# A change to a kernel

A Trainium2 kernel in raw Bass. Each change is traced through the code before it is run; then its result is given, and at the end why.

## The inputs

From the reference program:

~~~python
D_MODEL = 1024
BATCH = 1
SEQ = 512
DEPTH = 2
N_A = DEPTH // 2
N_B = DEPTH - N_A
POOL_WINDOWS = (2, 4, 8, 16)
POOL_GROUPS = len(POOL_WINDOWS)
GROUP_W = D_MODEL // POOL_GROUPS
MLA_HEADS = 8
QK_NOPE = 128
QK_ROPE = 64
V_HEAD = 128
Q_RANK = 768
KV_RANK = 256
ROPE_THETA = 10000.0
ATTN_SCALE = 1.0 / math.sqrt(QK_NOPE + QK_ROPE)
Q_BLOCK = 128
PEER_HEADS = 8
N_KEYS = 128
N_EXPERTS = N_KEYS * N_KEYS
PEER_TOPK = 16
PEER_DQ = 256
PEER_DHALF = PEER_DQ // 2
TOKEN_CHUNK = 128
PLE_DIM = 256
EPS = 1e-6
kernel_name = 'yoco_pool_mla_peer_ple_trunk'
_drawn_inputs = setup_inputs
def setup_inputs(seed: int = 0) -> dict:
    key = jax.random.key(seed)
    ks = jax.random.split(key, 24)
    f32 = jnp.float32
    def nrm(k, shape, fan_in):
        return jax.random.normal(k, shape, f32) * (fan_in ** -0.5)
    def gain(k, shape):
        return 1.0 + 0.02 * jax.random.normal(k, shape, f32)
    D = D_MODEL
    return {
        'x': jax.random.normal(ks[0], (BATCH, SEQ, D), f32),
        'p': jax.random.normal(ks[1], (DEPTH, BATCH, SEQ, PLE_DIM), f32),
        'positions': jax.random.randint(ks[2], (BATCH, 1), 0, 1024, jnp.int32) + jnp.arange(SEQ, dtype=jnp.int32)[None, :],
        'mix_norm': gain(ks[3], (DEPTH, D)),
        'ffn_norm': gain(ks[4], (DEPTH, D)),
        'pool_w': nrm(ks[5], (N_A, POOL_GROUPS, GROUP_W, GROUP_W), GROUP_W),
        'pool_scale': gain(ks[6], (N_A, D)),
        'kv_in_norm': gain(ks[7], (D,)),
        'w_dkv': nrm(ks[8], (D, KV_RANK + QK_ROPE), D),
        'kv_norm': gain(ks[9], (KV_RANK,)),
        'w_ukv': nrm(ks[10], (KV_RANK, MLA_HEADS * (QK_NOPE + V_HEAD)), KV_RANK),
        'w_dq': nrm(ks[11], (N_B, D, Q_RANK), D),
        'q_norm': gain(ks[12], (N_B, Q_RANK)),
        'w_uq': nrm(ks[13], (N_B, Q_RANK, MLA_HEADS * (QK_NOPE + QK_ROPE)), Q_RANK),
        'w_o': nrm(ks[14], (N_B, MLA_HEADS * V_HEAD, D), MLA_HEADS * V_HEAD),
        'peer_wq': nrm(ks[15], (DEPTH, D, PEER_HEADS * PEER_DQ), D),
        'peer_keys': nrm(ks[16], (DEPTH, PEER_HEADS, 2, N_KEYS, PEER_DHALF), PEER_DHALF),
        'peer_u': nrm(ks[17], (DEPTH, N_EXPERTS, D), D),
        'peer_v': nrm(ks[18], (DEPTH, N_EXPERTS, D), PEER_HEADS),
        'ple_norm': gain(ks[19], (DEPTH, D)),
        'ple_wg': nrm(ks[20], (DEPTH, D, D), D),
        'ple_wp': nrm(ks[21], (DEPTH, PLE_DIM, D), PLE_DIM),
        'final_norm': gain(ks[22], (D,)),
    }
def setup_inputs(seed=0):
    import zlib
    import numpy as np
    out = dict(_drawn_inputs(seed))
    spreads = {}
    factors = {'kv_in_norm': 8.0, 'kv_norm': 7.98, 'q_norm': 8.0, 'ple_norm': 7.437, 'final_norm': 2.819}
    for name, (base, spread) in spreads.items():
        noise = np.random.default_rng([zlib.crc32(name.encode()), seed]).standard_normal(out[name].shape)
        drawn = base * np.exp(spread * noise) if base else spread * noise
        out[name] = __import__('jax').numpy.asarray(drawn.astype(out[name].dtype))
    for name, factor in factors.items():
        out[name] = (out[name] * factor).astype(out[name].dtype)
    return out
~~~

## The kernel

This version passes the check below. Parts that the changes do not touch are left out, as marked.

~~~python
import numpy as np
import concourse.bass as bass
from concourse import mybir
from contextlib import ExitStack
F32 = mybir.dt.float32
BF16 = mybir.dt.bfloat16
I32 = mybir.dt.int32
U32 = mybir.dt.uint32
ALU = mybir.AluOpType
ACT = mybir.ActivationFunctionType
AX = mybir.AxisListType.X
P = 128
S, D, DEPTH = 512, 1024, 2
NC = S // P
DB = D // P
PAIRS = DEPTH * NC
WINDOWS = (2, 4, 8, 16)
GW = D // len(WINDOWS)
H, NOPE, ROPE, VH = 8, 128, 64, 128
HEAD_PAIRS = H // 2
HALF = ROPE // 2
QR, KVR = 768, 256
SCALE = 1.0 / float(np.sqrt(NOPE + ROPE))
PH, TOPK = 8, 16
KSEL = PH * TOPK
NEXP = P * P
PLE = 256
EPS = 1e-6
LOW = -3.0e38
RING = 2
PIECE = 2048
GROUP = 2
SLOTS = 9
DIAGS = 7
GATHERS = PAIRS * KSEL
LATE = 12
NEAR = 3 * D // 2
RANKED = 2
# ... lines 39 to 44 stand in the diff
FULL_ROWS, SHORT = 4, 4
FULL = FULL_ROWS * TOPK
CANDS = FULL + (TOPK - FULL_ROWS) * SHORT
G_KV, G_MIX1, G_PLE, G_CKV, G_Q = 0, DB, 2 * DB, 4 * DB, 4 * DB + KVR // P
G_MIX0 = G_Q + QR // P
G_FFN0 = G_MIX0 + DB
G_WIDTH = G_FFN0 + DB
# ... lines 52 to 67 left out
PLACED = [
# ... lines 69 to 146 left out
def incs(stage, g0, n):
    second = 1 if n == 2 else 0
    return {
        "pool": dict(normed=n, t_filled=n, t_copied=n, x_ready=n, pooled=n - 1, b_copied=0 if g0 else 1),
        "fnorm": dict(normed=n, hp_ready=n, t_filled=n if g0 else 2, t_copied=n if g0 else 2, gain_spread=1),
        **{name: dict(idx_ready=1) for name in RANKS},
        "latent": dict(normed=2 * n, hat_ready=n, t_filled=n + 1, t_copied=n + 1, m_copied=1, b_copied=1),
        "keys": dict(m_copied=2, b_copied=2),
        "dq": dict(normed=n, m_copied=1, b_copied=1, t_filled=n, t_copied=n),
        "uq": dict(m_copied=1, b_copied=1),
        "uqp": dict(m_copied=1, b_copied=1, t_filled=n, t_copied=n),
        "heads": dict(m_copied=2),
        "wo": dict(x_ready=n),
        "residual": dict(x_ready=1),
        "enorm": dict(normed=n, hat_ready=n, t_filled=n, t_copied=n),
# ... lines 162 to 168 stand in the diff
    }.get(stage, {})
def totals():
    count, at = {}, {}
    for st in SCHEDULE:
        at[st[:2]] = dict(count)
        for name, n in incs(*st).items():
            count[name] = count.get(name, 0) + n
    return at, count
AT, TOTAL = totals()
EMBED_GROUPS = [g0 for s, g0, n in SCHEDULE if s == "add"]
KEY_GROUPS = [g0 for i, (s, g0, n) in enumerate(SCHEDULE) if s == "asks0" and (g0 == 0 or any(
# ... lines 180 to 184 left out
def before(name, stage, g0):
    return AT[stage, g0].get(name, 0)
# ... lines 187 to 200 left out
    for (name, g0, i), n in PIECES.items():
        kept = [groups for kept_name, groups in KEPT if name == kept_name and g0 in groups and i < 4]
        held = HELD.get((name, i), ((), None, None))
        if kept or g0 in held[0]:
# ... lines 205 to 220 left out
def placed_parts(g):
    placed = [[] for _ in range(KSEL)]
    for name, g0, n, units in PLACED[g][0]:
        st = name, g0, n
        first = PARTS[st] - len(units)
        for i, unit in enumerate(units):
            placed[unit].append((st, first + i))
# ... lines 228 to 234 stand in the diff
def adds_on_dve(n):
    return DVE_DONE[n + 1]
def adds_on_pe(n):
    return n + 1 - DVE_DONE[n + 1]
def dots_and_adds():
    dots, adds, done, late = [], {}, 0, []
# ... lines 241 to 246 left out
    for n in range(GATHERS):
# ... lines 248 to 261 left out
def added_by(n):
    return ADDS[max(m for m in DVE_ADDED if m <= n)]
def run_between(stages, gather, close_pair=None):
    running, spread = {}, []
    def step():
        if spread:
            (stage, g0, n), part = spread[0]
            ended = next(running[stage, g0, n], "ended")
            if ended != STEP:
                assert part < PARTS[stage, g0, n] - 1 or ended == "ended", (stage, part)
                spread.clear()
# ... lines 273 to 277 left out
        stage, g0, n = st
# ... lines 279 to 299 left out
def trunk(nc, consts, pools, gcols, gains, positions, x, pT, uv, near, far, weights, keys, out):
    ctx = ExitStack()
    with ctx:
        def sb(name, shape, dt=F32):
            return ctx.enter_context(nc.sbuf_tensor(name, shape, dt))
        def sem(name):
            return ctx.enter_context(nc.semaphore(name))
        W2 = GROUP * P
        X = sb("X", [P, NC, D])
# ... lines 309 to 320 left out
        HP = sb("HP", [P, D])
        A = sb("A", [P, 2, D])
        TT = sb("TT", [P, DB, W2])
        TU = sb("TU", [P, DB, W2])
        SC = sb("SC", [P, PIECE])
# ... lines 326 to 332 left out
        slot = [sb(f"slot{i}", [P, 2 * D]) for i in range(SLOTS)]
        places = {"ring": ring, "slot": slot, "extra": extra, "KV": [KV[:, i * PIECE:(i + 1) * PIECE] for i in range(4)],
                  "KT": [KT[:, :, 2 * P:4 * P]]}
        diag = [sb(f"diag{i}", [P, P]) for i in range(DIAGS)]
# ... lines 337 to 340 left out
        gate = sb("gate", [P, RANKED, KSEL])
# ... lines 342 to 346 left out
        half_f = sb("half_f", [P, 2, KSEL])
        shifted = sb("shifted", [P, PH, TOPK])
        gsum = sb("gsum", [P, PH])
        grec = sb("grec", [P, PH])
        amax = sb("amax", [P, NC * H])
        nmax = sb("nmax", [P, NC * H])
        asum = sb("asum", [P, NC * H])
# ... lines 354 to 362 stand in the diff
        inv = cst[:, C_INV:C_INV + HALF]
        eps = cst[:, C_EPS:C_EPS + 1]
        def ps(name, width):
            return ctx.enter_context(nc.psum_tensor(name, [P, width], F32))
        acc = ps("acc", D)
        M = ps("M", D)
        T = ps("T", D)
        B = ps("B", D)
        MB = (M, B)
        blocks = "p (b t) -> p b t"
        sq_out = A[:, 1, D // 2:D].bitcast(BF16)
# ... lines 374 to 392 left out
        cst_loaded, cols_loaded = sem("cst_loaded"), sem("cols_loaded")
        rows_of_gains_loaded, scale_spread = sem("rows_of_gains_loaded"), sem("scale_spread")
        pools_loaded, positions_loaded, one_ready = sem("pools_loaded"), sem("positions_loaded"), sem("one_ready")
        zeros_ready, pe_warmed = sem("zeros_ready"), sem("pe_warmed")
        later_pools_loaded = sem("later_pools_loaded")
        half_pooled, half_ready = sem("half_pooled"), sem("half_ready")
        x_loaded = [sem(f"x_loaded{c}") for c in range(NC)]
        w_loaded = {"ring": [sem(f"ring_loaded{i}") for i in range(RING)],
                    "KV": [sem(f"kept_loaded{i}") for i in range(4)], "KT": [sem("held_loaded")],
                    "extra": [sem(f"extra_loaded{i}") for i in range(3)],
                    "slot": [sem(f"slot_loaded{i}") for i in range(SLOTS)]}
        keys_loaded = sem("keys_loaded")
        pt_loaded = sem("pt_loaded")
        gain_spread = sem("gain_spread")
        weights_used, last_embedded = sem("weights_used"), sem("last_embedded")
        normed = sem("normed")
        hat_ready, hp_ready, x_ready = sem("hat_ready"), sem("hp_ready"), sem("x_ready")
        t_filled = sem("t_filled")
        t_copied, m_copied, b_copied = sem("t_copied"), sem("m_copied"), sem("b_copied")
        squared, mixed, pooled = sem("squared"), sem("mixed"), sem("pooled")
        att_scored, att_maxed, att_exped = sem("att_scored"), sem("att_maxed"), sem("att_exped")
        att_normed, att_turned, att_copied, att_out = (sem("att_normed"), sem("att_turned"),
                                                       sem("att_copied"), sem("att_out"))
        gate_shifted, gate_exped = sem("gate_shifted"), sem("gate_exped")
        idx_ready, gate_ready = sem("idx_ready"), sem("gate_ready")
        rows_loaded = [sem(f"rows_loaded{i}") for i in range(SLOTS)]
        dotted_or_added, gelued, weighted = sem("dotted_or_added"), sem("gelued"), sem("weighted")
        diag_ready, pe_added = sem("diag_ready"), sem("pe_added")
        out_ready, out_stored = sem("out_ready"), sem("out_stored")
# ... lines 422 to 427 stand in the diff
        late_rows = ([ring[i // 4][:, 512 * (i % 4):512 * (i % 4) + 512] for i in range(4 * RING)] +
                     [SC[:, 512 * i:512 * i + 512] for i in range(4)])
        late_loaded = [sem(f"late_loaded{i}") for i in range(LATE)]
        def weight_of(n):
            late = n - (GATHERS - LATE)
            return best[:, 0, late:late + 1] if late >= 0 else w[:, n % SLOTS:n % SLOTS + 1]
        def used(name, g0, i):
            return PIECES[name, g0, i] + 1
        def norm_number(stage, g0, i=0):
            return before("normed", stage, g0) + i
        block = ctx.enter_context(nc.Block())
        @block.sync
        def _(sp):
            sp.dma_start(X[:, 0, :], x[0:P, :]).then_inc(x_loaded[0], 16)
# ... lines 442 to 446 left out
            for (name, g0, i), n in PIECES.items():
                if name == "ple_wp":
                    width, c = GROUP * P, g0 % NC
                    if groups:
                        sp.wait_ge(weights_used, last_wp)
                    if g0 < PAIRS - GROUP:
                        normed_by = "fnorm", g0 + GROUP
                        sp.wait_ge(t_filled, before("t_filled", *normed_by) + GROUP)
# ... lines 455 to 457 left out
                if had is not None and not there:
                    sp.wait_ge(weights_used, had + 1)
# ... lines 460 to 473 left out
                if n == FIRST_PIECES - 1:
                    sp.dma_start(KV[:, 4 * P:12 * P], pools[:, 4 * P:12 * P]).then_inc(later_pools_loaded, 16)
                    sp.dma_start(pos_i[:], positions).then_inc(positions_loaded, 16)
                    for c in range(1, NC):
                        sp.dma_start(X[:, c, :], x[c * P:(c + 1) * P, :]).then_inc(x_loaded[c], 16)
# ... lines 479 to 481 left out
        def _(pool):
            nc.gpsimd.memset(diag[0][:], 0.0).then_inc(zeros_ready, 1)
            nc.gpsimd.memset(rooted[:, :], 1.0).then_inc(one_ready, 1)
            for g in range(PAIRS):
                for k in range(KSEL):
                    if k in ranks_of(g):
                        pool.wait_ge(idx_ready, before("idx_ready", ranks_of(g)[k], g) + 1)
                    n, s = g * KSEL + k, (g * KSEL + k) % SLOTS
                    if n < SLOTS:
                        if s >= FIRST_SLOT:
                            pool.wait_ge(weights_used, s - FIRST_SLOT + 2)
                    elif on_dve(n - SLOTS):
                        pool.wait_ge(dotted_or_added, ADDS[n - SLOTS])
                    else:
                        pool.wait_ge(pe_added, adds_on_pe(n - SLOTS))
                    width = 2 * D if n < GATHERS - LATE else NEAR
                    nc.gpsimd.indirect_dma_start(
                        out=slot[s][:, 0:width], out_offset=None, in_=uv[g // NC] if n < GATHERS - LATE else near,
                        in_offset=bass.IndirectOffsetOnAxis(ap=idx[:, g % RANKED, k:k + 1], axis=0),
# ... lines 501 to 507 stand in the diff
                    in_offset=bass.IndirectOffsetOnAxis(ap=idx[:, (PAIRS - 1) % RANKED, k:k + 1], axis=0),
                ).then_inc(late_loaded[i], 16)
        @block.tensor
        def _(pe):
            def piece(name, g0, i):
                where, h, loads, _, _ = HOMES[PIECES[name, g0, i]]
                pe.wait_ge(w_loaded[where][h], 16 * (loads + 1))
                return places[where][h]
            def transposes(src, n, width=P, at=0):
                for b in range(n):
                    last = nc.tensor.transpose(T[0:width, at + b * P:at + (b + 1) * P],
                                               src[:, b * width:(b + 1) * width], ident)
                return last
# ... lines 521 to 526 left out
            def products(g0, n, name, pieces, lhsT, kb, cols, at=lambda i: i * 256):
                for i in pieces:
# ... lines 529 to 533 left out
                    last.then_inc(weights_used, 1)
# ... lines 535 to 538 left out
            def warm(times, dst=M, by=diag[0][:]):
                for _ in range(times):
                    last = nc.tensor.matmul(dst[:, 0:P], by, by, start=True, stop=True)
                return last
            def spread(dst, row):
                for half in range(2):
                    at = ROWS + 2 * row + half
# ... lines 546 to 549 left out
            def gain_stage(g, n):
                pe.wait_ge(m_copied, before("m_copied", "gain", g))
                spread(M, 3).then_inc(gain_spread, 1)
                yield
            def renorm_stage(g, n):
                pe.wait_ge(t_copied, before("t_copied", "renorm", g))
                spread(T, 1 + g // NC).then_inc(gain_spread, 1)
                yield
                yield
                pe.wait_ge(hp_ready, before("hp_ready", "renorm", g) + 1)
            def pool_stage(g0, n):
                if g0 == 0:
# ... lines 562 to 566 left out
                    spread(acc, 1).then_inc(gain_spread, 1)
                yield
                for i in range(n):
# ... lines 570 to 583 left out
                    last.then_inc(t_filled, 1)
# ... lines 585 to 601 left out
                    last.then_inc(pooled if i < n - 1 else weights_used, 1)
            def fnorm_stage(g0, n):
                if g0 == 0:
# ... lines 605 to 607 left out
                    for half in range(2):
                        pe.wait_ge((half_ready, x_ready)[half], 1)
                        transposes(X[:, 0, half * 512:half * 512 + 512], 4, at=half * 512).then_inc(t_filled, 1)
# ... lines 611 to 615 left out
                spread(M, 1 + g0 // NC).then_inc(gain_spread, 1)
# ... lines 617 to 621 left out
            def asks_stage(half, g0, n):
                stage, width = f"asks{half}", n * P
                lo = place_of(g0) * P
# ... lines 625 to 641 left out
                def scores(p):
# ... lines 643 to 648 left out
                    for i in range(n):
                        for e in range(2):
                            at = (p % 2) * 512 + (2 * i + e) * P
# ... lines 652 to 664 left out
            def latent_stage(g0, n):
                t0 = before("t_copied", "latent", g0)
# ... lines 667 to 705 left out
            def dq_stage(g0, n):
# ... lines 707 to 710 left out
                for i in range(n):
# ... lines 712 to 714 left out
                    transposes(A[:, i, :], QR // P).then_inc(t_filled, 1)
            def uq_stage(g0, n):
                pe.wait_ge(t_copied, before("t_copied", "uq", g0))
                wait_mb("uq", g0)
                for q in range(4):
                    wp = piece("w_uq_nope", g0, q)
                    for e in range(2):
                        if e:
                            yield STEP
                        at = (2 * (q % 2) + e) * W2
# ... lines 725 to 728 left out
                    last.then_inc(weights_used, 1)
                    yield
            def uqp_stage(g0, n):
# ... lines 732 to 735 left out
                for i in range(n):
# ... lines 737 to 739 left out
                    transposes(qpe[i], H, ROPE).then_inc(t_filled, 1)
# ... lines 741 to 789 left out
            def enorm_stage(g0, n):
                for i in range(n):
# ... lines 792 to 794 left out
                    transposes(A[:, i, :], DB).then_inc(t_filled, 1)
            def gates_stage(g0, n):
                pe.wait_ge(t_copied, before("t_copied", "gates", g0))
                wait_mb("gates", g0, n)
                for i in range(4):
# ... lines 800 to 804 left out
                    last.then_inc(weights_used, 1)
                    yield
            def half_product(ch, i, wp):
                half, k0 = i // 2, 4 * (i % 2)
                for k in range(4):
                    last = nc.tensor.matmul(MB[ch][:, half * 512:half * 512 + 512],
                                            TT[:, k0 + k, ch * P:(ch + 1) * P], wp[:, k * 512:k * 512 + 512],
                                            start=(k0 + k == 0), stop=(k0 + k == DB - 1))
                return last
            def wp_stage(g0, n):
                pe.wait_ge(b_copied, before("b_copied", "wp", g0))
                wp = piece("ple_wp", g0 - 1, 0)
                for half in range(2):
                    if half:
                        yield STEP
                    last = product(B[:, half * 512:half * 512 + 512], pt, 1, wp[:, half * 1024:half * 1024 + 1024],
                                   2, 512)
                last.then_inc(last_embedded, 1)
                yield
# ... lines 824 to 837 stand in the diff
                wait_mb("add", g0, n)
                wp = piece("ple_wp", g0, 0)
                for i in range(n):
                    if i:
                        yield STEP
                    for half in range(2):
                        last = product(MB[i][:, half * 512:half * 512 + 512], pt, i,
                                       wp[:, half * 1024:half * 1024 + 1024], 2, 512)
                last.then_inc(weights_used, 1)
                yield
            stages = dict(pool=pool_stage, fnorm=fnorm_stage, asks0=lambda g, n: asks_stage(0, g, n),
# ... lines 849 to 851 left out
                          gain=gain_stage, renorm=renorm_stage)
            def gather(n):
                if on_dve(n):
                    return
                g, k = divmod(n, KSEL)
                mine = [m for m in range(g * KSEL, (g + 1) * KSEL) if not on_dve(m)]
                if n == mine[0] and g:
                    pe.wait_ge(x_ready, before("x_ready", "residual", g - 1) + 1)
                s = n % SLOTS
                pe.wait_ge(diag_ready, adds_on_pe(n))
                whole = [m for m in mine if m < GATHERS - LATE]
                for half in range(2 if n in whole else 1):
# ... lines 864 to 870 stand in the diff
                if n >= GATHERS - WARM_LAST:
                    warm(2, M, ident)
            run_between(stages, gather)
        @block.scalar
        def _(act):
            def norms(stage, g0, srcs, width, i=0):
                n = norm_number(stage, g0, i)
                for j, src in enumerate(srcs):
# ... lines 879 to 881 left out
                    nc.scalar.activation(sq_out[:, 0:width], src, ACT.Square, accum_out=ss[:, n + j:n + j + 1]
# ... lines 883 to 886 left out
                nc.scalar.activation(rms[:, n:n + len(srcs)], ss[:, n:n + len(srcs)], ACT.Sqrt, bias=eps,
                                     scale=1.0 / width).then_inc(normed, len(srcs))
# ... lines 889 to 895 left out
            def gain_stage(g, n):
                yield
                act.wait_ge(gain_spread, before("gain_spread", "gain", g) + 1)
                act.wait_ge(weights_used, used("ple_wg", 2, 2))
                nc.scalar.activation(final_gain, M[:, :], ACT.Copy).then_inc(m_copied, 1)
            def fnorm_stage(g0, n):
# ... lines 902 to 906 left out
                for i in range(n):
                    yield
                    act.wait_ge(t_filled, before("t_filled", "fnorm", g0) + i + 1)
                    lo = place_of(g0 + i) * P
                    nc.scalar.activation(TT[:, :, lo:lo + P], T[:, :].rearrange(blocks, t=P), ACT.Copy
                                         ).then_inc(t_copied, 1)
            def asks_stage(half, g0, n):
                stage = f"asks{half}"
                for p in range(4):
                    yield
                    act.wait_ge(weights_used, used("wq", g0, 4 * half + p))
                    if p >= 2:
                        act.wait_ge(t_filled, before("t_filled", stage, g0) + p - 1)
                    nc.scalar.activation(asked[:, p % 2, :, 0:n * P],
                                         (B, M)[p % 2][:, :].rearrange("p (e t) -> p e t", e=2)[:, :, 0:n * P],
                                         ACT.Copy).then_inc((b_copied, m_copied)[p % 2], 1)
# ... lines 923 to 926 left out
            def rank_stage(name, g, n):
# ... lines 928 to 931 left out
                if g == 0:
                    r = norm_number("fnorm", 0)
                    act.wait_ge(hp_ready, 1)
# ... lines 935 to 938 left out
            def latent_stage(g0, n):
# ... lines 940 to 943 left out
                act.wait_ge(weights_used, used("w_dkv", g0, 0))
                yield from norms("latent", g0, [MB[i][:, 0:KVR] for i in range(n)], KVR, n)
            def keys_stage(g0, n):
                c = g0 % NC
                yield
                act.wait_ge(weights_used, used("w_ukv_k", g0, 0))
                for i in range(2):
                    nc.scalar.activation(KT[:, 4 * i:4 * i + 4, c * P:(c + 2) * P], MB[i][:, :].rearrange(blocks, t=W2),
                                         ACT.Copy).then_inc(copied[i], 1)
                yield
                act.wait_ge(weights_used, used("w_ukv_v", g0, 0))
                for i in range(n):
                    nc.scalar.activation(V[:, c + i, :], MB[i][:, :], ACT.Copy).then_inc(copied[i], 1)
            def dq_stage(g0, n):
                for _ in range(3):
                    yield
                act.wait_ge(weights_used, used("w_dq", g0, 2))
                yield from norms("dq", g0, [MB[i][:, 0:QR] for i in range(n)], QR)
            def uq_stage(g0, n):
                for half in range(2):
                    yield
                    yield
                    act.wait_ge(weights_used, used("w_uq_nope", g0, 2 * half + 1))
                    nc.scalar.activation(QT[:, 4 * half:4 * half + 4, :], MB[half][:, :].rearrange(blocks, t=W2),
                                         ACT.Copy).then_inc(copied[half], 1)
            def uqp_stage(g0, n):
                for _ in range(3):
                    yield
                for i in range(n):
                    yield
                    act.wait_ge(t_filled, before("t_filled", "uqp", g0) + i + 1)
                    nc.scalar.activation(QPT[:, :, i * P:(i + 1) * P], T[0:ROPE, :].rearrange(blocks, t=P), ACT.Copy
                                         ).then_inc(t_copied, 1)
            def heads_stage(g, n):
# ... lines 978 to 980 left out
                at = (g % GROUP) * P
                def copy(k):
# ... lines 983 to 985 left out
                    nc.scalar.activation(probT[:, :, 0:width], T[:, :].rearrange("p (e s) -> p e s", e=2)[:, :, 0:width],
                                         ACT.Copy).then_inc(att_copied, 1)
                def exp(k):
                    act.wait_ge(att_maxed, pair0 + k + 1)
                    for e in range(2):
                        n = c * H + 2 * k + e
                        nc.scalar.activation(prob[:, k % 2, e, 0:width], B[:, e * 512:e * 512 + width], ACT.Exp,
                                             bias=nmax[:, n:n + 1], scale=SCALE, accum_out=asum[:, n:n + 1]
# ... lines 994 to 1011 left out
            def gates_stage(g0, n):
                for _ in range(4):
                    yield
                act.wait_ge(weights_used, used("ple_wg", g0, 3))
                for i in range(n):
                    nc.scalar.activation(A[:, i, :], MB[i][:, :], ACT.Sigmoid).then_inc(copied[i], 1)
# ... lines 1018 to 1025 left out
                        c = (g0 + i) % NC
                        act.wait_ge(out_ready, c + 1)
                        act.dma_start(out[c * P:(c + 1) * P, :], outs[c]).then_inc(out_stored, 16)
            def tail_stage(g0, n):
                c = g0 % NC
                act.wait_ge(half_summed, 2)
# ... lines 1032 to 1051 stand in the diff
                yield
            stages = dict(pool=pool_stage, fnorm=fnorm_stage, asks0=lambda g, n: asks_stage(0, g, n),
                          asks1=lambda g, n: asks_stage(1, g, n), trig=trig_stage,
                          rank0=lambda g, n: rank_stage("rank0", g, n), rank1=lambda g, n: rank_stage("rank1", g, n),
                          rank_a=lambda g, n: rank_stage("rank_a", g, n), rank_b=lambda g, n: rank_stage("rank_b", g, n),
                          rank_c=lambda g, n: rank_stage("rank_c", g, n),
                          rank_d=lambda g, n: rank_stage("rank_d", g, n),
                          rank_e=lambda g, n: rank_stage("rank_e", g, n),
                          latent=latent_stage, keys=keys_stage, dq=dq_stage, uq=uq_stage, uqp=uqp_stage,
                          heads=heads_stage, enorm=enorm_stage, gates=gates_stage, add=add_stage, tail=tail_stage,
                          gain=gain_stage)
            def gather(n):
                g, k = divmod(n, KSEL)
# ... lines 1065 to 1070 stand in the diff
                nc.scalar.activation(weight_of(n), act_a[:, s:s + 1], ACT.Copy, scale=gate[:, g % RANKED, k:k + 1]
                                     ).then_inc(weighted, 1)
                if not on_dve(n):
                    if adds_on_pe(n) == DIAGS:
                        act.wait_ge(pe_warmed, 1)
                    act.wait_ge(weighted, n + 1)
                    if not slot_frees_diag(n) and adds_on_pe(n) > DIAGS:
                        act.wait_ge(pe_added, adds_on_pe(n) - DIAGS)
                    nc.scalar.activation(diag[adds_on_pe(n) % DIAGS][:], ident, ACT.Copy, scale=weight_of(n)
                                         ).then_inc(diag_ready, 1)
            act.wait_ge(scale_spread, 1)
            nc.scalar.activation(pool_scale, B[:, :], ACT.Copy).then_inc(b_copied, 1)
# ... lines 1083 to 1087 left out
        def _(dve):
            steps = [0]
            def step(ins):
                ins.then_inc(dve_steps, 1)
                steps[0] += 1
            def settle():
                dve.wait_ge(dve_steps, steps[0])
            def reciprocal_rms(stage, g0, i=0):
                n = norm_number(stage, g0, i)
                dve.wait_ge(normed, n + 1)
# ... lines 1098 to 1100 left out
            def columns(at, n):
                return gc[:, at:at + n].unsqueeze(2).broadcast_to([P, n, P])
            def pool_stage(g0, n):
                def mix(i):
                    g = g0 + i
                    r = reciprocal_rms("pool", g0, i)
                    if g >= 2:
                        dve.wait_ge(t_filled, before("t_filled", "pool", g0) + i)
                    nc.vector.tensor_scalar(hpool[:, g % 2, :], X[:, g, :], r, None, ALU.mult).then_inc(mixed, 1)
                def turned(i):
                    if g0 + i == 0:
                        dve.wait_ge(cols_loaded, 16)
                    dve.wait_ge(t_filled, before("t_filled", "pool", g0) + i + 1)
                    nc.vector.tensor_tensor(
                        TP.rearrange("p a (b t) -> p a b t", t=P), T[:, :].rearrange("p (a b t) -> p a b t", a=2, t=P),
                        gc[:, G_MIX0:G_MIX0 + DB].rearrange("p (a b) -> p a b", a=2).unsqueeze(3)
                        .broadcast_to([P, 2, DB // 2, P]), ALU.mult).then_inc(t_copied, 1)
                def product_done(i):
                    if i < n - 1:
                        dve.wait_ge(pooled, before("pooled", "pool", g0) + i + 1)
                    else:
                        dve.wait_ge(weights_used, used("pool_w", g0, 0))
                def add_first():
                    dve.wait_ge(b_copied, 1)
                    for half in range(2):
                        at = slice(half * 512, half * 512 + 512)
# ... lines 1127 to 1158 left out
            def fnorm_stage(g0, n):
                yield
                if g0 == 0:
                    for half in range(2):
                        dve.wait_ge(t_filled, before("t_filled", "fnorm", 0) + half + 1)
                        nc.vector.tensor_tensor(TT[:, 4 * half:4 * half + 4, 0:P],
                                                T[:, half * 512:half * 512 + 512].rearrange(blocks, t=P),
                                                columns(G_FFN0 + 4 * half, 4), ALU.mult).then_inc(t_copied, 1)
                for i in range(n):
# ... lines 1168 to 1173 left out
                    nc.vector.scalar_tensor_tensor(HN[i] if g else HP[:, :], X[:, g % NC, :], r, (M if g else acc)[:, :],
                                                   ALU.mult, ALU.mult).then_inc(hp_ready, 1)
# ... lines 1176 to 1319 left out
            def rope(dst, src, heads, c, tmp):
# ... lines 1321 to 1327 left out
                lo, hi = slice(0, HALF), slice(HALF, ROPE)
# ... lines 1329 to 1335 left out
            def latent_stage(g0, n):
                c, t0 = g0 % NC, before("t_filled", "latent", g0)
# ... lines 1338 to 1343 left out
                for i in range(n):
                    yield
                    dve.wait_ge(t_filled, t0 + i + 1)
                    at = slice(i * P, (i + 1) * P)
# ... lines 1348 to 1369 left out
            def dq_stage(g0, n):
                for _ in range(4):
                    yield
                for i in range(n):
# ... lines 1374 to 1376 left out
                    nc.vector.tensor_scalar(A[:, i, 0:QR], MB[i][:, 0:QR], r, None, ALU.mult).then_inc(copied[i], 1)
                nb = QR // P
                for i in range(n):
                    yield
                    dve.wait_ge(t_filled, before("t_filled", "dq", g0) + i + 1)
                    nc.vector.tensor_tensor(TT[:, 0:nb, i * P:(i + 1) * P], T[:, 0:QR].rearrange(blocks, t=P),
                                            columns(G_Q, nb), ALU.mult).then_inc(t_copied, 1)
            def uqp_stage(g0, n):
                yield
                yield
                dve.wait_ge(weights_used, used("w_uq_pe", g0, 1))
# ... lines 1388 to 1423 left out
            def wo_stage(g0, n):
                for _ in range(4):
                    yield
                dve.wait_ge(weights_used, used("w_o", g0, 3))
                for i in range(n):
                    c = (g0 + i) % NC
                    nc.vector.tensor_tensor(X[:, c, :], X[:, c, :], MB[i][:, :], ALU.add).then_inc(x_ready, 1)
                    if i < n - 1:
                        yield STEP
            def residual_stage(g, n):
                dve.wait_ge(pe_added, adds_on_pe((g + 1) * KSEL - 1))
                dve.wait_ge(dotted_or_added, added_by((g + 1) * KSEL - 1))
                nc.vector.tensor_tensor(X[:, g % NC, :], X[:, g % NC, :], acc[:, :], ALU.add).then_inc(x_ready, 1)
                yield
            def enorm_stage(g0, n):
                yield
                for i in range(n):
# ... lines 1441 to 1443 left out
                    nc.vector.tensor_scalar(A[:, i, :], X[:, (g0 + i) % NC, :], r, None, ALU.mult).then_inc(hat_ready, 1)
                for i in range(n):
                    yield
                    dve.wait_ge(t_filled, before("t_filled", "enorm", g0) + i + 1)
                    nc.vector.tensor_tensor(TT[:, :, i * P:(i + 1) * P], T[:, :].rearrange(blocks, t=P),
                                            columns(G_PLE + (g0 // NC) * DB, DB), ALU.mult).then_inc(t_copied, 1)
            def add_stage(g0, n):
                yield
                dve.wait_ge(weights_used, used("ple_wp", g0, 0))
                for i in range(n):
                    name = ("m_copied", "b_copied")[i]
                    dve.wait_ge(copied[i], before(name, "add", g0))
                    nc.vector.tensor_tensor(A[:, i, :], A[:, i, :], MB[i][:, :], ALU.mult).then_inc(copied[i], 1)
                    yield STEP
                for i in range(n):
                    c, name = (g0 + i) % NC, ("m_copied", "b_copied")[i]
                    dve.wait_ge(copied[i], before(name, "add", g0) + 1)
                    nc.vector.tensor_tensor(X[:, c, :], X[:, c, :], A[:, i, :], ALU.add).then_inc(x_ready, 1)
                    if i < n - 1:
                        yield STEP
                if g0 >= NC:
                    yield
                    yield
                    if g0 == NC:
                        dve.wait_ge(m_copied, before("m_copied", "gain", PAIRS - 1) + 1)
                    for i in range(n):
                        c = (g0 + i) % NC
                        r = reciprocal_rms("add", g0, i)
                        nc.vector.scalar_tensor_tensor(outs[c], X[:, c, :], r, final_gain, ALU.mult, ALU.mult
                                                       ).then_inc(out_ready, 1)
            def tail_stage(g0, n):
                c = g0 % NC
                halves = [slice(half * 512, half * 512 + 512) for half in range(2)]
                def add_far(i):
                    n = GATHERS - LATE + i
                    dve.wait_ge(late_loaded[i], 16)
                    dve.wait_ge(weighted, n + 1)
# ... lines 1481 to 1517 stand in the diff
                settle()
                for at in halves:
                    nc.vector.tensor_scalar(outs[c][:, at], outs[c][:, at], out_rstd[:, 0:1], None, ALU.mult
                                            ).then_inc(out_ready, 1)
                yield
            stages = dict(pool=pool_stage, fnorm=fnorm_stage, asks0=lambda g, n: asks_stage(0, g, n),
# ... lines 1524 to 1531 left out
                          renorm=renorm_stage)
            late = []
            def add_late():
                while late:
                    n = late.pop()
                    g, k = divmod(n, KSEL)
                    s, Xc = n % SLOTS, X[:, g % NC, :]
                    dve.wait_ge(weighted, n + 1)
                    if n - 1 in ADDS and ADDS[n - 1] > DOTS[n]:
                        dve.wait_ge(dotted_or_added, ADDS[n - 1])
                    nc.vector.scalar_tensor_tensor(Xc, slot[s][:, D:2 * D], w[:, s:s + 1], Xc,
                                                   ALU.mult, ALU.add).then_inc(dotted_or_added, 1)
            def gather(n):
                g, k = divmod(n, KSEL)
# ... lines 1546 to 1557 stand in the diff
                    late.append(n)
            def close_pair(g):
                add_late()
            dve.wait_ge(cst_loaded, 16)
            step(nc.vector.tensor_scalar(place[:], iota, float(P), None, ALU.mult))
            settle()
# ... lines 1564 to 1593 left out
     w_o, peer_wq, peer_keys, peer_u, peer_v, ple_norm, ple_wg, ple_wp, final_norm) = (
# ... lines 1595 to 1643 left out
~~~

## The check

Each version is built for the chip and then run in the instruction-level simulator with its race detector on. The run must end, and the outputs must be finite and agree with the reference within bounds. A version can fail by a data race, a semaphore race, a deadlock, NaN or inf, wrong values, a read of memory that it has not written, or a refusal by the build. The simulator fills memory that was never written with NaN and refuses most reads of bytes that still belong to an earlier tile. The race detector takes semaphore waits and drains, with what follows from them, as order. Queue order serves between TensorE's matmuls and transposes, except in the row-tile case below; on another engine it does not order a compute instruction's write after an earlier compute instruction's read, whatever the distance. It also counts as data races, when nothing orders them, two engines on one PSUM bank and 32-partition quadrant, reads included; two matmuls from different row tiles of one tiling mode into one bank and quadrant; and two Pool instructions in which different Q7 cores both read or both write the same 16 partitions, the cores being counted from each operand's start partition. A wait on an engine's compute instruction covers its earlier compute instructions. Most reads of SBUF or PSUM bytes last written under another tensor's name are refused, padding included.

## Change 1, to the kernel above

~~~diff
--- before.py
+++ after.py
@@ -39,6 +39,11 @@
 DESCRIPTORS = 2048
 ROWS = 64
 WARM, WARM_AGAIN, WARM_LAST = 11, 3, 5
+FAR_ON_PE = (5, 6)
+FAR_ORDER = FAR_ON_PE + tuple(i for i in range(LATE) if i not in FAR_ON_PE)
+HP_MOVES = GATHERS - KSEL + 40
+TAIL_COLUMNS = ((0, 512), (512, 768), (768, 1024))
+QUARTER_AT = (0, 512, 256, 768)
 STEP = "step"
 C_IDENT, C_MASK, C_IOTA, C_INV, C_EPS = 0, P, 2 * P, 2 * P + TOPK, 2 * P + TOPK + HALF
 C_WIDTH = C_EPS + 1
@@ -162,7 +167,7 @@
         "gates": dict(m_copied=1, b_copied=second),
         "add": dict(m_copied=1, b_copied=second, x_ready=n, normed=n if g0 >= NC else 0),
         "renorm": dict(hp_ready=1, gain_spread=1),
-        "tail": dict(normed=1, t_filled=2, t_copied=2),
+        "tail": dict(normed=1, t_filled=4, t_copied=4),
         "gain": dict(m_copied=1, gain_spread=1),
         "asks0": dict(b_copied=2, m_copied=2, t_filled=4, t_copied=4),
         "asks1": dict(b_copied=2, m_copied=2, t_filled=4, t_copied=4),
@@ -228,7 +233,7 @@
     return placed
 def on_dve(n):
     g, k = divmod(n, KSEL)
-    return n < GATHERS - LATE and PLACED[g][1][k] == "D"
+    return n == GATHERS - 1 or (n < GATHERS - LATE and PLACED[g][1][k] == "D")
 DVE_DONE = [0]
 for _n in range(GATHERS):
     DVE_DONE.append(DVE_DONE[-1] + on_dve(_n))
@@ -354,9 +359,9 @@
         arec = sb("arec", [P, NC * H])
         pos_i = sb("pos_i", [P, NC], I32)
         pos_f = sb("pos_f", [P, NC])
-        single = sb("single", [P, 7])
-        out_ss, out_rms = single[:, 0:2], single[:, 2:4]
-        rooted, out_bias, out_rstd = single[:, 4:5], single[:, 5:6], single[:, 6:7]
+        single = sb("single", [P, 9])
+        out_ss, out_rms = single[:, 0:3], single[:, 3:5]
+        rooted, out_bias, out_rstd = single[:, 5:6], single[:, 6:8], single[:, 8:9]
         ident = cst[:, C_IDENT:C_IDENT + P]
         mask = cst[:, C_MASK:C_MASK + P]
         iota = cst[:, C_IOTA:C_IOTA + TOPK]
@@ -422,6 +427,8 @@
         dve_steps = sem("dve_steps")
         half_summed, hat_scaled, half_gated, half_added = (sem("half_summed"), sem("hat_scaled"), sem("half_gated"),
                                                            sem("half_added"))
+        gate_sums = dict(zip(TAIL_COLUMNS, (M[:, 0:512], M[:, 512:768], acc[:, 0:256])))
+        hp_moved, columns_multiplied = sem("hp_moved"), sem("columns_multiplied")
         out_squared, out_biased, out_rooted = sem("out_squared"), sem("out_biased"), sem("out_rooted")
         trig_shifted, trig_done = sem("trig_shifted"), sem("trig_done")
         copied = (m_copied, b_copied)
@@ -501,7 +508,7 @@
                     ).then_inc(rows_loaded[s], 16)
             pool.wait_ge(weights_used, used("ple_wp", PAIRS - 2, 0))
             pool.wait_ge(last_embedded, 1)
-            for i in range(LATE):
+            for i in FAR_ORDER:
                 k = KSEL - LATE + i
                 nc.gpsimd.indirect_dma_start(
                     out=late_rows[i], out_offset=None, in_=far,
@@ -824,14 +831,34 @@
             def tail_stage(g0, n):
                 t0 = before("t_copied", "tail", g0)
                 pe.wait_ge(t_copied, t0)
+                for i in FAR_ON_PE:
+                    pe.wait_ge(late_loaded[i], 16)
+                    nc.tensor.matmul(acc[:, 512:D], diag[adds_on_pe(GATHERS - LATE + i) % DIAGS][:], late_rows[i],
+                                     start=False, stop=(i == FAR_ON_PE[-1])).then_inc(pe_added, 1)
+                wg = [piece("ple_wg", g0, i) for i in range(4)]
+                def gated(k, lo, hi):
+                    at = (k % 4) * 512 + lo % 512
+                    return nc.tensor.matmul(gate_sums[lo, hi], TT[:, k, 0:P], wg[2 * (lo // 512) + k // 4][:, at:at + hi - lo],
+                                            start=(k == 0), stop=(k == DB - 1))
                 for half in range(2):
                     pe.wait_ge(half_summed, half + 1)
-                    transposes(X[:, g0 % NC, half * 512:half * 512 + 512], 4, at=half * 512).then_inc(t_filled, 1)
+                    for quarter in (2 * half, 2 * half + 1):
+                        at = quarter * GW
+                        transposes(X[:, g0 % NC, at:at + GW], 2, at=QUARTER_AT[quarter]).then_inc(t_filled, 1)
                     if half == 0:
-                        warm(5, M, ident)
-                    pe.wait_ge(t_copied, t0 + half + 1)
-                    for i in (half, half + 2):
-                        half_product(0, i, piece("ple_wg", g0, i)).then_inc(weights_used, 1)
+                        warm(2, M, ident)
+                        for quarter in range(2):
+                            pe.wait_ge(t_copied, t0 + quarter + 1)
+                            for lo, hi in TAIL_COLUMNS:
+                                for k in (2 * quarter, 2 * quarter + 1):
+                                    gated(k, lo, hi)
+                    else:
+                        for lo, hi in TAIL_COLUMNS:
+                            for k in range(4, DB):
+                                if lo == 0 and k % 2 == 0:
+                                    pe.wait_ge(t_copied, t0 + k // 2 + 1)
+                                last = gated(k, lo, hi)
+                            last.then_inc(columns_multiplied, 1)
                 yield
             def add_stage(g0, n):
                 pe.wait_ge(pt_loaded, 16 * (EMBED_GROUPS.index(g0) + 1))
@@ -864,7 +891,8 @@
                     last = nc.tensor.matmul(acc[:, half * 512:half * 512 + 512],
                                             diag[adds_on_pe(n) % DIAGS][:],
                                             slot[s][:, D + half * 512:D + half * 512 + 512],
-                                            start=(n == mine[0]), stop=(n == (whole if half else mine)[-1]))
+                                            start=(n == mine[0]),
+                                            stop=(n == (whole if half else mine)[-1] and not (half and g == PAIRS - 1)))
                 last.then_inc(pe_added, 1)
                 if n == GATHERS - WARM_LAST:
                     wait_mb("tail", PAIRS - 1, 1)
@@ -1032,20 +1060,20 @@
                 yield from norms("tail", g0, rows(g0, 1), D)
                 nc.scalar.activation(out_rms[:, 0:1], ident[:, 0:1], ACT.Sigmoid)
                 act.wait_ge(hat_scaled, 1)
-                for half in range(2):
-                    at = slice(half * 512, half * 512 + 512)
-                    act.wait_ge(weights_used, used("ple_wg", g0, 2 + half))
-                    nc.scalar.activation(A[:, 0, at], M[:, at], ACT.Sigmoid,
+                for j, (lo, hi) in enumerate(TAIL_COLUMNS):
+                    act.wait_ge(columns_multiplied, j + 1)
+                    nc.scalar.activation(A[:, 0, lo:hi], gate_sums[lo, hi], ACT.Sigmoid,
                                          scale=rstd[:, norm_number("tail", g0):norm_number("tail", g0) + 1]
                                          ).then_inc(half_gated, 1)
-                    if half:
-                        nc.scalar.activation(out_rms[:, 0:1], out_ss[:, 0:1], ACT.Sqrt)
-                    act.wait_ge(half_added, half + 1)
-                    nc.scalar.activation(sq_out[:, at], X[:, c, at], ACT.Square, accum_out=out_ss[:, half:half + 1]
-                                         ).then_inc(out_squared, 1)
-                    act.wait_ge(out_squared, half + 1)
-                act.wait_ge(out_biased, 1)
-                nc.scalar.activation(out_rms[:, 1:2], out_ss[:, 1:2], ACT.Sqrt, bias=out_bias[:, 0:1], scale=1.0 / D
+                    if j < 2:
+                        act.wait_ge(half_added, j + 1)
+                        nc.scalar.activation(sq_out[:, lo:hi], X[:, c, lo:hi], ACT.Square, accum_out=out_ss[:, j:j + 1]
+                                             ).then_inc(out_squared, 1)
+                act.wait_ge(out_squared, 2)
+                nc.scalar.activation(out_rms[:, 0:1], out_ss[:, 0:1], ACT.Sqrt)
+                act.wait_ge(out_squared, 3)
+                act.wait_ge(out_biased, 2)
+                nc.scalar.activation(out_rms[:, 1:2], out_ss[:, 2:3], ACT.Sqrt, bias=out_bias[:, 1:2], scale=1.0 / D
                                      ).then_inc(out_rooted, 1)
                 act.wait_ge(out_ready, NC)
                 act.dma_start(out[c * P:(c + 1) * P, 0:D // 2], outs[c][:, 0:D // 2]).then_inc(out_stored, 16)
@@ -1065,6 +1093,10 @@
                 s = n % SLOTS
                 if k in ranks_of(g):
                     act.wait_ge(gate_ready, before("idx_ready", ranks_of(g)[k], g) + 1)
+                if n == HP_MOVES:
+                    act.wait_ge(t_copied, before("t_copied", "tail", g))
+                    act.wait_ge(hp_ready, before("hp_ready", "renorm", g) + 1)
+                    nc.scalar.activation(T[:, :], HP[:, :], ACT.Copy).then_inc(hp_moved, 1)
                 act.wait_ge(dotted_or_added, DOTS[n])
                 nc.scalar.activation(act_a[:, s:s + 1], a[:, s:s + 1], ACT.Gelu_apprx_tanh).then_inc(gelued, 1)
                 act.wait_ge(gelued, n + 1)
@@ -1481,37 +1513,51 @@
                     settle()
                     return nc.vector.scalar_tensor_tensor(X[:, c, halves[1]], late_rows[i], weight_of(n),
                                                           X[:, c, halves[1]], ALU.mult, ALU.add)
-                for i in range(2):
-                    step(add_far(i))
+                near_half, far_half = halves
                 dve.wait_ge(pe_added, adds_on_pe(GATHERS - 1))
-                nc.vector.tensor_tensor(X[:, c, halves[0]], X[:, c, halves[0]], acc[:, halves[0]], ALU.add
-                                        ).then_inc(half_summed, 1)
-                for i in range(2, 4):
-                    step(add_far(i))
-                for half in range(2):
-                    dve.wait_ge(t_filled, before("t_filled", "tail", g0) + half + 1)
-                    nc.vector.tensor_tensor(TT[:, 4 * half:4 * half + 4, 0:P],
-                                            T[:, half * 512:half * 512 + 512].rearrange(blocks, t=P),
-                                            columns(G_PLE + DB + 4 * half, 4), ALU.mult).then_inc(t_copied, 1)
-                    if half == 0:
-                        for i in range(4, LATE - 1):
+                dve.wait_ge(dotted_or_added, added_by(GATHERS - 1))
+                step(nc.vector.tensor_tensor(X[:, c, near_half], X[:, c, near_half], acc[:, near_half], ALU.add))
+                dve.wait_ge(weighted, GATHERS)
+                settle()
+                s = (GATHERS - 1) % SLOTS
+                nc.vector.scalar_tensor_tensor(X[:, c, near_half], slot[s][:, D:D + 512], weight_of(GATHERS - 1),
+                                               X[:, c, near_half], ALU.mult, ALU.add).then_inc(half_summed, 1)
+                for quarter in range(4):
+                    if quarter == 2:
+                        dve.wait_ge(pe_added, adds_on_pe(GATHERS - 1) + len(FAR_ON_PE))
+                        step(nc.vector.tensor_tensor(X[:, c, far_half], X[:, c, far_half], acc[:, far_half], ALU.add))
+                        for i in FAR_ORDER[len(FAR_ON_PE):-1]:
                             step(add_far(i))
-                        add_far(LATE - 1).then_inc(half_summed, 1)
+                        add_far(FAR_ORDER[-1]).then_inc(half_summed, 1)
+                    dve.wait_ge(t_filled, before("t_filled", "tail", g0) + quarter + 1)
+                    nc.vector.tensor_tensor(TT[:, 2 * quarter:2 * quarter + 2, 0:P],
+                                            T[:, QUARTER_AT[quarter]:QUARTER_AT[quarter] + GW].rearrange(blocks, t=P),
+                                            columns(G_PLE + DB + 2 * quarter, 2), ALU.mult).then_inc(t_copied, 1)
                 m = norm_number("tail", g0)
                 dve.wait_ge(normed, m + 1)
                 nc.vector.reciprocal(rstd[:, m:m + 1], rms[:, m:m + 1]).then_inc(hat_scaled, 1)
                 dve.wait_ge(half_summed, 2)
                 dve.wait_ge(last_embedded, 1)
-                for half, at in enumerate(halves):
-                    dve.wait_ge(half_gated, half + 1)
+                for j, (lo, hi) in enumerate(TAIL_COLUMNS):
+                    at = slice(lo, hi)
+                    dve.wait_ge(half_gated, j + 1)
                     step(nc.vector.tensor_tensor(A[:, 0, at], A[:, 0, at], B[:, at], ALU.mult))
                     settle()
                     nc.vector.tensor_tensor(X[:, c, at], X[:, c, at], A[:, 0, at], ALU.add).then_inc(half_added, 1)
-                    dve.wait_ge(half_added, half + 1)
+                    dve.wait_ge(half_added, j + 1)
+                    if j == 2:
+                        nc.vector.tensor_tensor_reduce(
+                            out=SC[:, at], in0=X[:, c, at], in1=X[:, c, at], scale=1.0, scalar=0.0,
+                            op0=ALU.mult, op1=ALU.add, accum_out=out_ss[:, 2:3]).then_inc(out_squared, 1)
                     step(nc.vector.tensor_tensor(outs[c][:, at], X[:, c, at], final_gain[:, at], ALU.mult))
-                    if half == 0:
+                    if j == 0:
                         dve.wait_ge(out_squared, 1)
-                        nc.vector.tensor_scalar(out_bias[:, :], out_ss[:, 0:1], 1.0 / D, EPS, ALU.mult, ALU.add
+                        nc.vector.tensor_scalar(out_bias[:, 0:1], out_ss[:, 0:1], 1.0 / D, EPS, ALU.mult, ALU.add
+                                                ).then_inc(out_biased, 1)
+                    if j == 1:
+                        dve.wait_ge(out_squared, 2)
+                        dve.wait_ge(out_biased, 1)
+                        nc.vector.tensor_scalar(out_bias[:, 1:2], out_ss[:, 1:2], 1.0 / D, out_bias[:, 0:1], ALU.mult, ALU.add
                                                 ).then_inc(out_biased, 1)
                 dve.wait_ge(out_rooted, 1)
                 step(nc.vector.reciprocal(out_rstd[:, :], out_rms[:, 1:2]))
@@ -1546,12 +1592,11 @@
                 s = n % SLOTS
                 if n == GATHERS - 1:
                     add_late()
-                    dve.wait_ge(pe_added, adds_on_pe(GATHERS - LATE - 1))
-                    dve.wait_ge(dotted_or_added, added_by(GATHERS - 1))
-                    step(nc.vector.tensor_tensor(X[:, g % NC, 512:D], X[:, g % NC, 512:D], acc[:, 512:D], ALU.add))
+                if n == HP_MOVES + SLOTS:
+                    dve.wait_ge(hp_moved, 1)
                 dve.wait_ge(rows_loaded[s], 16 * (n // SLOTS + 1))
                 nc.vector.tensor_tensor_reduce(
-                    out=slot[s][:, 0:D], in0=slot[s][:, 0:D], in1=HP[:, :], scale=1.0, scalar=0.0,
+                    out=slot[s][:, 0:D], in0=slot[s][:, 0:D], in1=(HP if n < HP_MOVES + SLOTS else T)[:, :], scale=1.0, scalar=0.0,
                     op0=ALU.mult, op1=ALU.add, accum_out=a[:, s:s + 1]).then_inc(dotted_or_added, 1)
                 add_late()
                 if on_dve(n) and n < GATHERS - 1:
~~~

### Trace

1. Hunks in order.
 - Constants: `FAR_ON_PE`, `FAR_ORDER`, `HP_MOVES`, `TAIL_COLUMNS`, `QUARTER_AT`.
 - `incs`: tail `t_filled` and `t_copied` go from 2 to 4.
 - `on_dve`: gather 1023 becomes a DVE add, shifting `adds_on_pe` there.
 - `single`: 7 to 9 columns, new slices.
 - New `gate_sums` (M, acc), semaphores `hp_moved`, `columns_multiplied`.
 - Pool: late gathers issued in `FAR_ORDER`.
 - PE tail: two far matmuls into acc[:,512:D], quarter transposes into T, three gate sums.
 - PE gather: `stop` flag of the last pair's far half.
 - ACT tail: three column ranges, new square-root inputs.
 - ACT gather: HP copied into T at `HP_MOVES`.
 - DVE tail: reordered sums, quarters, three column ranges, a reduce into SC.
 - DVE gather: old far-half add removed, dot reads T from `HP_MOVES + SLOTS`.

2. Numbers. GATHERS = 8*128 = 1024, so late gathers are n = 1012..1023 with i = 0..11. HP_MOVES = 1024-128+40 = 936, and DVE switches at n = 945. FAR_ORDER is 5,6,0,1,2,3,4,7,8,9,10,11. Gather 1023 has slot 1023%9 = 6 and weight best[:,0,11:12].

3. Is each late row added once? Near half: PE adds 1012..1022, as `on_dve(1023)` is now true, and DVE adds 1023 from `slot[s][:, D:D + 512]`. NEAR is 1536, so those 512 columns were gathered, and the dot of 1023 waited `rows_loaded`. Far half: PE takes 5 and 6; DVE takes `FAR_ORDER[2:-1]`, nine rows, then 11. That is twelve rows, each once. `weight_of(1023)` is guarded by `dve.wait_ge(weighted, GATHERS)`.

4. Do diags 5 and 6 still hold their weights at the tail? Let a be the PE count at 1012. Then 1017 has a+5, 1018 has a+6, and 1019..1022 have a+7..a+10, which modulo 7 reuse a..a+3. Neither a+5 nor a+6 is overwritten. `diag_ready` for them was waited in PE's earlier gathers. The two far matmuls raise `pe_added` by 2, and DVE waits `adds_on_pe(GATHERS - 1) + len(FAR_ON_PE)` before reading acc far.

5. Accumulation state. The far half's last whole gather no longer stops; the matmuls of rows 5 and 6 use `start=False`, with stop on 6. The near-half groups touch acc bank 0 only, so the far bits survive. The Trainium skill's PSUM page has a matmul without first_mm add where the bit is set and clear bits only for its own bank; the far sum therefore continues. While PE writes acc bank 1, DVE reads acc[:,0:512], bank 0: no collision.

6. Does the added DVE gather upset `dotted_or_added`? DVE still has `if on_dve(n) and n < GATHERS - 1`, so 1023 never enters `late` and never raises that semaphore through `add_late`. The bodies of `dots_and_adds` and `DVE_ADDED` are left out; if they gave 1023 an extra increment, `added_by(GATHERS - 1)` would hang. The printed consumer already excludes 1023, but the table's matching exclusion cannot be seen. Pool only asks `ADDS[n - SLOTS]`, at most 1014. This stays a residual risk.

7. HP into T. ACT waits all pre-tail `t_copied` and renorm's `hp_ready`, then writes T as fp32, legal in PSUM. DVE waits `hp_moved` before the dot of 945. That dot has one PSUM input, T, beside SBUF slot, which is legal. Could PE write T during 945..1023? All T fills counted before the tail have been copied, and renorm's spread of T is consumed before `hp_ready`. Tail transposes wait `half_summed` 1, raised by DVE after all dots. Could ACT hang because an enorm lies after unit 40 of pair 7? The `PLACED` table is left out, so the position cannot be confirmed.

8. Quarters. PE writes T[0:256] (bank 0) and T[512:768] (bank 1), then after `half_summed` 2 T[256:512] and T[768:1024]. DVE reads quarter 0 in bank 0 while quarter 1 goes to bank 1. `half_summed` 2 comes after both first copies on DVE, so bank 0 is free for quarter 2. DVE reads quarter 2 while PE may write quarter 3 in the other bank. Four fills and four copies match `incs`. TT blocks are 2q and 2q+1, and PE's waits t0+1, t0+2, then for k = 4 t0+3 and for k = 6 t0+4 cover them.

9. Gate sums occupy M bank 0, M bank 1 and acc bank 0: three banks, so interleaved starts do not clear one another. Acc bank 0 is reused after `half_summed` 1, whose DVE instruction follows the read of acc near. Weight index: k = 5, lo = 768 gives piece 3, columns 512+256..1024, agreeing with `half_product`'s layout (piece 2*half + k//4). The small `warm(2, M, ident)` precedes the sums on PE and lands in M bank 0, restarted by k = 0. ACT reads a bank only after its `columns_multiplied`; PE then writes only the remaining banks.

10. Removed `weights_used` increments: the only printed wait on these four was ACT's, replaced by `columns_multiplied`. Pool's `used("ple_wp", PAIRS - 2, 0)` is an earlier piece.

11. Final sums. DVE j=0 raises `half_added` 1; ACT squares into `out_ss[:,0:1]`; DVE writes bias 0. At j=1 DVE waits `out_squared` 2 and `out_biased` 1, then bias 1 = ss1/D + bias 0. At j=2 the DVE reduce raises `out_squared` to 3. Can ACT's wait for 2 be met by the wrong increments? The DVE one follows DVE's own wait for 2, so the order is fixed. ACT's sigmoid for j+1 needs no DVE step beyond `half_added` j+1, so no cycle. The root uses ss2/D + bias 1, the full mean with EPS once. The second write of `out_rms[:,0:1]` follows the `out_squared` 2 wait, after the earlier sigmoid write.

12. `SC[:, 768:1024]` overlaps late row 9 (SC 512..1024). DVE read that row in `add_far(9)`, and `dve.wait_ge(half_summed, 2)` orders the write after it, same tensor name. `single` slices 0:3, 3:5, 5, 6:8, 8 fit 9 columns without overlap. A mixed immediate and [P,1] scalar is allowed by the Trainium skill's VectorE page.

13. X ordering. `X near += acc` is a step, followed by `settle()` before the slot add; `X far += acc` is a step, and `add_far` settles first. PE transposes of X near overlap no X write: DVE's far writes come after its `t_filled` waits for quarters 0 and 1. DVE's later X writes follow `half_gated`, which follows `columns_multiplied` and the norm.

14. Weighing. No printed line shows a fault. The riskiest new access is the dot's read of T, closed by `hp_moved` before it and `half_summed` after it; the remaining doubts are possible hangs in the unseen `PLACED` and `dots_and_adds`. The forecast is a pass.

Verdict before the run: it passes the check (chance of passing: 79 in 100).

### Result

The version passed the check. It also gave the right result on a Trainium2 chip.

## Why change 1 passed

A near version failed with a data race:

~~~text
PsumBankConflict: PSUM bank conflict (core 0): DVE READ(T) and the earlier PE WRITE(T) both use PSUM bank 4, partitions 0-31, and nothing orders them: the earlier instruction is PE instruction #3404 and engine DVE is only synchronized with PE instructions through #3402.
Prior Instruction I-8968 :  PE Matmult out=[dt.float32@T_set+384:[[1024, 128], [1, 128]]] in=[dt.float32@cst_set:[[305, 128], [1, 128]], dt.float32@X_set+3456:[[4096, 128], [1, 128]]] start_tensor_calc=True stop_tensor_calc=True is_transpose=True tile_size=(128, 128) tile_position=(0, 0)  update:S[t_filled]++1
[cut]
~~~

From that version to this one (the hunks that bear on the fault; 3 others are left out):

~~~diff
--- before.py
+++ after.py
@@ -44,4 +44,5 @@
 HP_MOVES = GATHERS - KSEL + 40
 TAIL_COLUMNS = ((0, 512), (512, 768), (768, 1024))
+QUARTER_AT = (0, 512, 256, 768)
 STEP = "step"
 C_IDENT, C_MASK, C_IOTA, C_INV, C_EPS = 0, P, 2 * P, 2 * P + TOPK, 2 * P + TOPK + HALF
@@ -843,12 +845,12 @@
                     for quarter in (2 * half, 2 * half + 1):
                         at = quarter * GW
-                        transposes(X[:, g0 % NC, at:at + GW], 2, at=at).then_inc(t_filled, 1)
+                        transposes(X[:, g0 % NC, at:at + GW], 2, at=QUARTER_AT[quarter]).then_inc(t_filled, 1)
                     if half == 0:
                         warm(2, M, ident)
                         for quarter in range(2):
                             pe.wait_ge(t_copied, t0 + quarter + 1)
-                            for lo in (0, 512):
+                            for lo, hi in TAIL_COLUMNS:
                                 for k in (2 * quarter, 2 * quarter + 1):
-                                    gated(k, lo, lo + 512)
+                                    gated(k, lo, hi)
                     else:
                         for lo, hi in TAIL_COLUMNS:
@@ -1530,5 +1532,5 @@
                     dve.wait_ge(t_filled, before("t_filled", "tail", g0) + quarter + 1)
                     nc.vector.tensor_tensor(TT[:, 2 * quarter:2 * quarter + 2, 0:P],
-                                            T[:, quarter * GW:quarter * GW + GW].rearrange(blocks, t=P),
+                                            T[:, QUARTER_AT[quarter]:QUARTER_AT[quarter] + GW].rearrange(blocks, t=P),
                                             columns(G_PLE + DB + 2 * quarter, 2), ALU.mult).then_inc(t_copied, 1)
                 m = norm_number("tail", g0)
~~~

The easiest place to break is the quarter transposes. `T` is two PSUM banks wide, 512 fp32 columns each, and PE fills quarter 1 while DVE may still be reading quarter 0: PE waits on no copy between them.

`QUARTER_AT = (0, 512, 256, 768)` puts those quarters in different banks. Quarters 2 and 3 also differ; before them PE waits for the second `half_summed`, which DVE raises after copying quarters 0 and 1.

The near version used `at=at`. The named write, `T_set+384` from `X_set+3456` (3*1024+384), is the second block of quarter 1, T[256:512], in the bank of quarter 0. DVE's likely access is its quarter 0 copy: it is synchronised through #3402, two instructions before #3404. Disjoint columns do not help. The message and the Trainium skill's PSUM page both give the rule: two engines must be ordered within one bank and 32-partition quadrant.

`gate_sums` likely removes a second conflict: in the near version ACT could read M[:, 512:768] while PE wrote M[:, 768:1024]. No run shows that one alone.

The other new accesses hold too: the diags of gathers 1017 and 1018 are not reused by 1019 to 1022, and the dot's read of T follows `hp_moved`. The version also ran correctly on the chip.

The trace in hindsight. Step 8 decided it: quarters 0 and 1 in different banks, and the second `half_summed` after both copies. Step 9 covers the separate gate-sum banks. Step 5 misstates one rule, though its conclusion holds: among fp32 matmuls and transposes, as here, one without `first_mm` clears no bits, and only one with `first_mm` clears them, over its own bank and the quadrants it writes. Step 14 ranks the dot's read of T as riskiest, whereas the near version broke at the quarters, already closed in step 8. Steps 6 and 7 left possible hangs open because `dots_and_adds` and the `PLACED` table are left out; the pass settles both. Step 10's "is an earlier piece" rests on the left-out `PIECES` order, and the run ended, so that wait was met.

To carry over. When a transpose-and-copy pipeline is cut into pieces smaller than a PSUM bank, check that the piece TensorE may write while VectorE reads its predecessor lies in another bank, or is ordered behind that read.
